# A change to a kernel

A Trainium2 kernel in raw Bass for eight cores. Each change is traced through the code before it is run; then its result is given, and at the end why.

## The inputs

From the reference program:

~~~python
D_MODEL = 2048
BATCH = 1
SEQ = 512
DEPTH = 2
N_A_LAYERS = DEPTH // 2
N_B_LAYERS = DEPTH - N_A_LAYERS
EPS = 1e-6
ROPE_THETA = 500000.0
Q_BLOCK = 128
NEG = -1e30
MLA_HEADS = 16
MLA_Q_LORA = 512
MLA_KV_LORA = 512
MLA_NOPE = 128
MLA_ROPE = 64
MLA_QK = MLA_NOPE + MLA_ROPE
MLA_V = 128
MLA_WIDTH = MLA_HEADS * MLA_V
MLA_IN = MLA_Q_LORA + MLA_KV_LORA + MLA_ROPE + MLA_WIDTH
SWA_HEADS = 32
SWA_KV_HEADS = 8
SWA_GROUP = SWA_HEADS // SWA_KV_HEADS
SWA_HEAD_DIM = 64
SWA_ROPE = SWA_HEAD_DIM // 4
SWA_WINDOW = 128
SWA_WIDTH = SWA_HEADS * SWA_HEAD_DIM
SWA_KV_WIDTH = SWA_KV_HEADS * SWA_HEAD_DIM
SWA_IN = 2 * SWA_WIDTH
kernel_name = 'yoco_mla_swa_sink_hybrid'
_drawn_inputs = setup_inputs
def setup_inputs(seed: int = 0) -> dict:
    key = jax.random.key(seed)
    ks = jax.random.split(key, 24)
    f32 = jnp.float32
    def w(k, shape, fan_in):
        return jax.random.normal(k, shape, f32) * (fan_in ** -0.5)
    def gain(k, shape):
        return 1.0 + 0.02 * jax.random.normal(k, shape, f32)
    nA, nB = N_A_LAYERS, N_B_LAYERS
    x = jax.random.normal(ks[0], (BATCH, SEQ, D_MODEL), f32)
    offsets = jax.random.randint(ks[1], (BATCH, 1), 0, 4096, dtype=jnp.int32)
    positions = offsets + jnp.arange(SEQ, dtype=jnp.int32)[None, :]
    return {
        'x': x,
        'positions': positions,
        'a_norm': gain(ks[2], (nA, D_MODEL)),
        'a_w_in': w(ks[3], (nA, D_MODEL, MLA_IN), D_MODEL),
        'a_q_latent_norm': gain(ks[4], (nA, MLA_Q_LORA)),
        'a_w_q_up': w(ks[5], (nA, MLA_Q_LORA, MLA_HEADS * MLA_QK), MLA_Q_LORA),
        'a_kv_latent_norm': gain(ks[6], (nA, MLA_KV_LORA)),
        'a_w_kv_up': w(ks[7], (nA, MLA_KV_LORA, MLA_HEADS * (MLA_NOPE + MLA_V)), MLA_KV_LORA),
        'a_q_head_norm': gain(ks[8], (nA, MLA_QK)),
        'a_k_head_norm': gain(ks[9], (nA, MLA_QK)),
        'a_w_o': w(ks[10], (nA, MLA_WIDTH, D_MODEL), MLA_WIDTH),
        'kv_norm': gain(ks[11], (D_MODEL,)),
        'kv_w': w(ks[12], (D_MODEL, 2 * SWA_KV_WIDTH), D_MODEL),
        'kv_k_head_norm': gain(ks[13], (SWA_HEAD_DIM,)),
        'b_norm': gain(ks[14], (nB, D_MODEL)),
        'b_w_in': w(ks[15], (nB, D_MODEL, SWA_IN), D_MODEL),
        'b_q_head_norm': gain(ks[16], (nB, SWA_HEAD_DIM)),
        'b_sinks': 0.5 * jax.random.normal(ks[17], (nB, SWA_HEADS), f32),
        'b_w_o': w(ks[18], (nB, SWA_WIDTH, D_MODEL), SWA_WIDTH),
    }
def setup_inputs(seed=0):
    import zlib
    import numpy as np
    out = dict(_drawn_inputs(seed))
    spreads = {}
    factors = {'a_norm': 8.0,
     'a_q_latent_norm': 8.0,
     'a_kv_latent_norm': 8.0,
     'a_q_head_norm': 8.0,
     'a_k_head_norm': 8.0,
     'kv_norm': 8.0,
     'kv_k_head_norm': 8.0,
     'b_norm': 8.0,
     'b_q_head_norm': 8.0,
     'b_sinks': 196.972}
    for name, (base, spread) in spreads.items():
        noise = np.random.default_rng([zlib.crc32(name.encode()), seed]).standard_normal(out[name].shape)
        drawn = base * np.exp(spread * noise) if base else spread * noise
        out[name] = __import__('jax').numpy.asarray(drawn.astype(out[name].dtype))
    for name, factor in factors.items():
        out[name] = (out[name] * factor).astype(out[name].dtype)
    return out
~~~

## The kernel

This version passes the check below. Parts that the changes do not touch are left out, as marked.

~~~python
from contextlib import ExitStack
import concourse.bass as bass
from concourse import mybir
import numpy as np
ALU = mybir.AluOpType
ACT = mybir.ActivationFunctionType
F32 = mybir.dt.float32
F32R = mybir.dt.float32r
BF16 = mybir.dt.bfloat16
I32 = mybir.dt.int32
AX_X = mybir.AxisListType.X
N_CORES = 8
P = 128
S = 512
D = 2048
KD = D // P
OWN = S // N_CORES
# ... lines 18 to 24 stand in the diff
TWO_PI = 2.0 * np.pi
MAGIC = 12582912.0
A_HEADS = 16
LORA = 512
KL = LORA // P
NOPE = 128
# ... lines 31 to 36 left out
A_GRP = 4
GROUPS_A = A_HEADS // A_GRP
TT = S // P
B_HEADS = 32
B_KV = 8
B_GRP = B_HEADS // B_KV
HD = 64
BH = 8
B_SCALE = HD ** -0.5
PAIRS_B = B_HEADS // 2
QW = B_HEADS * HD
# ... lines 48 to 54 stand in the diff
RING_A = 6
# ... lines 56 to 61 stand in the diff
    0, 128, 256, 384, 512, 640, 704, 706, 850, 994)
G_A, G_KV, G_B, G_QA, G_KVA, G_QN, G_KN, G_QR, G_KR, G_SINK, G_BK, G_BQ, G_END = (
# ... lines 64 to 70 left out
XK_UNITS, XK_CH = 8, 2
# ... lines 72 to 87 left out
    for _ in range(3):
# ... lines 89 to 92 left out
class Plan:
    def __init__(self):
        self.src, self.start = [], {}
        self.w_of, self.used, self.half = [], [], {}
        add = self.add
# ... lines 98 to 108 left out
        for w, (name, _) in enumerate(self.src):
# ... lines 110 to 116 left out
        self.before = [r - RING_A if r >= RING_A else None for r in range(count)]
        self.loads = [16 * (r // RING_A + 1) for r in range(count)]
        self.plain, self.place = [], {}
        for i in range(KVW_UNITS):
            self.plain += [("kvw", i), ("bin", i)]
        self.plain += [("bin", i) for i in range(KVW_UNITS, 16 * NB)]
# ... lines 123 to 131 stand in the diff
            self.w_of.append(len(self.w_of))
            index.append(len(self.src))
            self.src.append((name, len(index) - 1))
def trunk(nc, io):
    plan = Plan()
    with ExitStack() as ctx:
        base = (nc.sbuf_base + 31) // 32 * 32
        ctx.enter_context(nc.sbuf_tensor("arena", [P, ARENA // 4], F32))
        def place(offset, *buffers):
            made = []
            for name, shape, dt in buffers:
                width = int(np.prod(shape[1:])) * (2 if dt == BF16 else 4)
                made.append(nc.alloc_sbuf_tensor_at(name, shape, dt, offset=base + offset))
                offset += (width + 31) // 32 * 32
            assert offset <= ARENA - 64, (buffers[-1][0], offset)
            return *made, offset
# ... lines 148 to 160 left out
        low_a, _ = place(at_x - 4 * RING_A * UW, ("low_a", [P, RING_A, UW], F32R))
        ident, perm, ones = (cst[:, c:c + P] for c in (C_IDENT, C_PERM, C_ONES))
        stack = cst[:, C_STACK:C_INV]
        xk_hi, xk_lo, at_x1 = place(at_x, ("xk_hi", [P, KD, S], F32R), ("xk_lo", [P, KD, S], F32R))
        xk_raw, _ = place(at_x + 4 * KD * S, ("xk_raw", [P, KD, S], F32))
        qn, at_b, = place(at_x, ("qn", [P, A_HEADS, 2 * WIN], F32R))
        c_hi, c_lo, qr, v_tok, prob_t, end = place(
# ... lines 168 to 171 left out
        raw_b, end = place(at_b, ("raw_b", [P, RING_B, UW], F32))
        assert end <= at_x1
        raw_c, _ = place(at_x - 8 * RING_A * UW, ("raw_c", [P, LAST_A, UW], F32))
        xq, at_t = place(at_x1, ("xq", [P, 2, KD, WIN], F32R))
        kr_raw, kr0, krg, kr_t1, end = place(
            at_v, *((n, [P, S], F32) for n in ("kr_raw", "kr0", "krg", "kr_t1")))
        assert end <= at_x1
        k_hi, k_lo, k_tok, prob, end = place(
# ... lines 180 to 182 left out
        xkv, end = place(at_x1, ("xkv", [P, KD, WIN], F32))
        gate, cq_raw, at_th, = place(at_t, ("gate", [P, KD, WIN], F32), ("cq_raw", [P, KL, WIN], F32))
        sq_c, ckv, end = place(at_t, ("sq_c", [P, 2, S], F32), ("ckv", [P, KL, S], F32))
        assert end <= at_t + 4 * KD * WIN
        cq_sq, _ = place(at_th, ("cq_sq", [P, KL, WIN], F32))
        th, end = place(at_th, ("th", [P, KD // 2, WIN], F32))
# ... lines 189 to 195 stand in the diff
        kr_tok, kr_sq, q_raw, q_sq, q_g, rt1, rt2, rot, end = place(
            at_s, ("kr_tok", [P, TT, P], F32), ("kr_sq", [P, S], F32), ("q_raw", [P, Q_RING, WIN], F32),
            ("q_sq", [P, Q_RING, WIN], F32), ("q_g", [P, Q_RING, WIN], F32), ("rt1", [P, WIN], F32), ("rt2", [P, WIN], F32),
            ("rot", [P, 2, WIN], F32))
        k_sq, kr_h, kr_l, end = place(
            at_s + 4 * S, ("k_sq", [P, S], F32), ("kr_h", [P, 2, S], F32R), ("kr_l", [P, 2, S], F32R))
        pos_i, pos_f, angle, turn, red, fix, sines, cosines, end2 = place(
            at_s, ("pos_i", [P, TW], I32), *((n, [P, TW], F32) for n in (
                "pos_f", "angle", "turn", "red", "fix", "sines", "cosines")))
# ... lines 205 to 227 stand in the diff
        assert end <= at_t
        bank = [ctx.enter_context(nc.psum_tensor(f"bank{n}", [P, S], F32)) for n in range(8)]
        def sem(name):
            return ctx.enter_context(nc.semaphore(name))
        ld = [sem(f"ld{n}") for n in range(RING_A)]
        ld_b = [sem(f"ld_b{n}") for n in range(RING)]
        s_used_b = sem("s_used_b")
# ... lines 235 to 244 stand in the diff
        s_cqsq, s_cqn, s_cqh, s_cql = (sem(n) for n in ("s_cqsq", "s_cqn", "s_cqh", "s_cql"))
        s_sqc, s_cn, s_ch, s_cl = (sem(n) for n in ("s_sqc", "s_cn", "s_ch", "s_cl"))
        s_gm, s_th, s_gate = sem("s_gm"), sem("s_th"), sem("s_gate")
        s_red, s_sin, s_spr, s_tab, s_tabt, s_tabs = (sem(n) for n in (
            "s_red", "s_sin", "s_spr", "s_tab", "s_tabt", "s_tabs"))
        s_krg, s_krp, s_krrot, s_krt, s_krtok, s_krsq, s_krsum = (sem(n) for n in (
            "s_krg", "s_krp", "s_krrot", "s_krt", "s_krtok", "s_krsq", "s_krsum"))
        s_qsq, s_qg, s_qp, s_rot, s_qrh, s_qrl, s_qh, s_ql, s_qs, s_qsc, s_rqt, s_rqm, s_rqn = (sem(n) for n in (
            "s_qsq", "s_qg", "s_qp", "s_rot", "s_qrh", "s_qrl", "s_qh", "s_ql", "s_qs", "s_qsc", "s_rqt", "s_rqm", "s_rqn"))
        s_k, s_kc, s_kss, s_kmean, s_rk, s_ksc, s_ktr, s_kh, s_kd = (sem(n) for n in (
            "s_k", "s_kc", "s_kss", "s_kmean", "s_rk", "s_ksc", "s_ktr", "s_kh", "s_kd"))
        s_sc, s_max, s_exp, s_rden, s_pn = (sem(n) for n in ("s_sc", "s_max", "s_exp", "s_rden", "s_pn"))
        s_pt, s_pt_a, s_pt_d, s_pv, s_of, s_ogh, s_ogl = (sem(n) for n in (
            "s_pt", "s_pt_a", "s_pt_d", "s_pv", "s_of", "s_ogh", "s_ogl"))
        s_v, s_va, s_vd = sem("s_v"), sem("s_va"), sem("s_vd")
        s_x1sq, s_x1h, s_acc1, s_accd, s_x1t, s_x1tok, s_sum1, s_mean1, s_r1 = (sem(n) for n in (
            "s_x1sq", "s_x1h", "s_acc1", "s_accd", "s_x1t", "s_x1tok", "s_sum1", "s_mean1", "s_r1"))
        s_kvh, s_kt, s_vb, s_ktsq, s_ssk, s_rkb, s_kro, s_kdup, s_kbt, s_kbh, s_kbl = (sem(n) for n in (
            "s_kvh", "s_kt", "s_vb", "s_ktsq", "s_ssk", "s_rkb", "s_kro", "s_kdup", "s_kbt", "s_kbh", "s_kbl"))
        s_qsb, s_ssq, s_rqb, s_qro, s_qt, s_qsth, s_qstl = (sem(n) for n in ("s_qsb", "s_ssq", "s_rqb", "s_qro", "s_qt", "s_qsth", "s_qstl"))
        s_sb, s_nmxb, s_expb, s_pb, s_ptb, s_ptb_e, s_pvb = (sem(n) for n in (
            "s_sb", "s_nmxb", "s_expb", "s_pb", "s_ptb", "s_ptb_e", "s_pvb"))
        s_gt, s_thb, s_ogb, s_y = (sem(n) for n in ("s_gt", "s_thb", "s_ogb", "s_y"))
# ... lines 268 to 275 left out
        N_WO = N_PH + KD + Q_CHUNKS
# ... lines 277 to 283 stand in the diff
            return bank[7 * (1 - t % 2)] if g else bank[2 + t % 2]
# ... lines 285 to 292 left out
        def raw(r, n):
            return raw_a[:, plan.slot[r], 0:n]
        def high(r):
            return high_a[:, plan.slot[r], :]
        def low(r):
            return low_a[:, plan.slot[r], :]
# ... lines 299 to 305 stand in the diff
            return raw_c[:, slot + (n - RING_B) % 2 * RING_A, :]
        def used_b(name, i):
            return plan.place[name, i] + 1
        def unit(name, i):
            return plan.start[name][i]
        def used(r):
            return plan.used[plan.w_of[r]]
# ... lines 313 to 330 left out
        def tile_ready(engine, name, signal, g, t):
            if t < TT - 1:
                engine.wait_ge(signal, (TT - 1) * g + t + 1)
            else:
                engine.wait_ge(s_used, used(unit(name, 2 * g + 1)))
# ... lines 336 to 339 left out
        def end_gate(j):
            return split_end("gate", 2 * j + 1)
        def end_ckv(j):
            return split_end("ckv", 2 * j + 1)
# ... lines 344 to 350 stand in the diff
        def _(sp):
            sp.dma_start(gains[:, :], io["gains"]).then_inc(s_gains, 16)
            def residual(m):
# ... lines 354 to 371 stand in the diff
                squares[0] += 1
                if q >= SQ_RING:
                    sp.wait_ge(s_xsq, q - SQ_RING + 1)
                sp.dma_start(sq_raw[q % SQ_RING][:, :], io["xs"][q]).then_inc(ld_b[XK_UNITS + q % SQ_RING], 16)
            for r, (name, i) in enumerate(plan.src):
                before = plan.before[r]
                if before is not None:
                    sp.wait_ge(s_used, used(before))
                sp.dma_start(raw(r, UW), io[name][i]).then_inc(ld[plan.slot[r]], 16)
                if name == "ckv" and i < 2:
                    for n in range(XK_UNITS // 2 * i, XK_UNITS // 2 * (i + 1)):
                        sp.dma_start(xk_raw[:, XK_CH * n:XK_CH * n + XK_CH, :], io["xk"][n]).then_inc(ld_b[n], 16)
                if (name, i) == ("ckv", 2):
                    sp.dma_start(cst[:, :], io["consts"]).then_inc(s_cst, 16)
                    sp.dma_start(pos_i[:, :], io["pos"]).then_inc(s_pos, 16)
# ... lines 387 to 402 stand in the diff
                sp.dma_start(io["out"][:, g * S:(g + 1) * S], y[0:OWN, g, :]).then_inc(s_store, 16)
            sp.wait_ge(s_store, 16 * NB)
        @block.gpsimd
        def _(pool):
            chain = [0]
            def link(ins):
                chain[0] += 1
                ins.then_inc(s_chain_p, 1)
                pool.wait_ge(s_chain_p, chain[0])
            link(nc.gpsimd.memset(minus_half[:, :], -0.5))
            def inverse_root(dst, src, n):
                return nc.gpsimd.tensor_tensor(dst, src, minus_half[0:src.shape[0], 0:n], ALU.pow)
            def factors(n, tiles):
                pool.wait_ge(s_mean, n + 1)
                inverse_root(factor[:, n, 0:tiles], factor[:, n, 0:tiles], tiles).then_inc(s_pow, 1)
            def whole_turns(quarter):
                link(nc.gpsimd.tensor_scalar(turn[:, :], angle[:, :], 1.0 / TWO_PI, quarter, ALU.mult, ALU.add))
                link(nc.gpsimd.tensor_scalar(turn[:, :], turn[:, :], MAGIC, MAGIC, ALU.add, ALU.subtract))
                src = angle
                for piece in two_pi_parts():
                    link(nc.gpsimd.tensor_scalar(fix[:, :], turn[:, :], -piece, 1.0, ALU.mult, ALU.mult))
                    link(nc.gpsimd.tensor_tensor(red[:, :], fix[:, :], src[:, :], ALU.add))
                    src = red
# ... lines 426 to 436 left out
            link(nc.gpsimd.tensor_scalar(angle[:, :], pos_f[:, :], cst[:, C_INV:C_INV + 1], 1.0, ALU.mult, ALU.mult))
# ... lines 438 to 440 left out
            within_pi(0.25, cosines)
# ... lines 442 to 465 stand in the diff
                by = rk[:, g % 2, :, h % A_GRP].unsqueeze(2).to_broadcast([P, TT, P])
                nc.gpsimd.tensor_tensor(k_tok[:, :, at:at + NOPE], k_tok[:, :, at:at + NOPE], by, ALU.mult)
                nc.gpsimd.tensor_tensor(kr_s[:, h % 2, :, :], kr_tok[:, :, :], by, ALU.mult).then_inc(s_ksc, 1)
            def gated_low(h):
                pool.wait_ge(s_ogh, h + 1)
                nc.gpsimd.tensor_tensor(qn[:, h, WIN:2 * WIN], of[:, h % 2, :], qn[:, h, 0:WIN].bitcast(F32),
                                        ALU.subtract).then_inc(s_ogl, 1)
# ... lines 473 to 481 left out
            for h in range(A_HEADS):
                if h + 2 < A_HEADS:
                    scaled_keys(h + 2)
                for t, (at, rows, keys) in enumerate(Q_TILES):
                    pool.wait_ge(s_rden, 2 * h + t + 1)
                    v = prob[0:rows, h % 2, t, 0:keys]
# ... lines 488 to 490 left out
                    gated_low(h - 2)
# ... lines 492 to 498 stand in the diff
                else:
                    pool.wait_ge(s_acc1, j)
                    nc.gpsimd.tensor_tensor(acc_1[:, :], acc_1[:, :], x1_sq[:, j % 2, :], ALU.add).then_inc(s_acc1, 1)
            pool.wait_ge(s_acc1, KD)
# ... lines 503 to 508 stand in the diff
            inverse_root(rkb[:, :], ssk[:, :], 2 * B_KV).then_inc(s_rkb, 1)
            for g in range(NB):
                heads = slice(8 * g, 8 * g + 8)
                pool.wait_ge(s_ssq, g + 1)
                inverse_root(rqb[0:OWN, heads], ssq[0:OWN, heads], 8).then_inc(s_rqb, 1)
        @block.scalar
        def _(act):
# ... lines 516 to 521 left out
            done = [0]
            def split(r):
                name, i = plan.src[r]
                act.wait_ge(ld[plan.slot[r]], plan.loads[r])
                copy(high(r), raw(r, UW)).then_inc(s_hi, 1)
            def splits(end):
                while done[0] < end:
                    split(done[0])
                    done[0] += 1
            squared = [0]
            def input_squares(end):
                while squared[0] < end:
                    q = squared[0]
                    squared[0] += 1
                    act.wait_ge(ld_b[XK_UNITS + q % SQ_RING], 16 * (q // SQ_RING + 1))
# ... lines 537 to 573 left out
            def table_sines():
                for n, v in enumerate((sines, cosines)):
                    act.wait_ge(s_red, n + 1)
                    nc.scalar.activation(v[:, :], v[:, :], ACT.Sin).then_inc(s_sin, 1)
            def tables_out():
                act.wait_ge(s_spr, 2 * TAB_PARTS)
# ... lines 580 to 590 stand in the diff
            def head_pair_rotated(p):
# ... lines 592 to 623 left out
            for j in range(KD):
# ... lines 625 to 628 left out
                        latents_high(k)
# ... lines 630 to 637 stand in the diff
                    if i:
# ... lines 639 to 642 left out
                    if i >= 4 and i % 3 == 1:
# ... lines 644 to 650 stand in the diff
                    copy(k_tok[:, t, :], key_bank(g, t)[:, :])
# ... lines 652 to 657 stand in the diff
                    act.wait_ge(s_sc, 2 * h - 2)
# ... lines 659 to 661 left out
            def values(g):
# ... lines 663 to 669 stand in the diff
            splits(unit("kup", 0) + RING_A)
            values(0)
# ... lines 672 to 679 left out
            def probs_out(h):
                act.wait_ge(s_pt, 2 * h + 1)
# ... lines 682 to 687 left out
            keys_high(1)
# ... lines 689 to 711 stand in the diff
            gated_high(A_HEADS - 1)
            def own_tokens(m):
                act.wait_ge(s_x1t, m + 1)
                copy(x1_tok[0:OWN, m * S:(m + 1) * S], bank[4 + m % 2][OWN:P, :]).then_inc(s_x1tok, 1)
            def x1_parts(j):
# ... lines 717 to 719 left out
                square(x1_sq[:, j % 2, :], x1[:, j, :]).then_inc(s_x1sq, 1)
                copy(xkv[:, j, :], x1[:, j, :], gains[:, G_KV + j:G_KV + j + 1])
                copy(xb[:, j, :], x1[:, j, BAND:WIN], gains[:, G_B + j:G_B + j + 1]).then_inc(s_x1h, 1)
# ... lines 723 to 769 left out
            def stack_high(b):
                act.wait_ge(s_qt, b + 1)
                src = bank[4 + 2 * b][:, :].rearrange("p (h s) -> p h s", s=OWN)
# ... lines 773 to 831 left out
            for g in range(NB):
# ... lines 833 to 836 left out
                copy(tmp_q[0:OWN, g % 2, :], bank[n % 2][OWN:P, :]).then_inc(s_pa, 1)
        @block.vector
        def _(dve):
            chain = [0]
            def link(ins):
                chain[0] += 1
                ins.then_inc(s_chain_d, 1)
                dve.wait_ge(s_chain_d, chain[0])
# ... lines 845 to 849 left out
            def spread(n, rows):
# ... lines 851 to 853 left out
                for t, (a, b) in enumerate(rows):
                    ins = nc.vector.tensor_scalar(diag[a:b, t, a:b], ident[a:b, a:b], factor[a:b, n, t:t + 1], None,
                                                  ALU.mult)
# ... lines 857 to 866 stand in the diff
                    return
                rest(low(r), raw(r, UW), high(r)).then_inc(s_lo, 1)
            def splits(end):
                while done[0] < end:
                    split(done[0])
                    done[0] += 1
# ... lines 873 to 883 left out
            nc.vector.tensor_scalar(nsink[:, :], gains[:, G_SINK:G_SINK + PAIRS_B], -1.0, None,
                                    ALU.mult).then_inc(s_gain, 1)
            dve.wait_ge(s_gain, 1)
# ... lines 887 to 900 left out
            def query_mean():
                dve.wait_ge(s_sum, KL + 1)
                for e, (a, b) in enumerate(Q_ROWS):
                    t = TT - len(Q_ROWS) + e
                    ins = nc.vector.scalar_tensor_tensor(
# ... lines 906 to 914 left out
            def queries_scaled():
                dve.wait_ge(s_spread, F_Q + 1)
                for k in range(KL):
                    ins = nc.vector.scalar_tensor_tensor(
# ... lines 919 to 988 left out
            def gate_scaled(b):
                dve.wait_ge(s_pd, gates_at[8 * b + 7] + 1)
                v = gate[:, 8 * b:8 * b + 8, :]
# ... lines 992 to 998 stand in the diff
            def latents_low(k):
# ... lines 1000 to 1008 left out
            for j in range(KD):
# ... lines 1010 to 1018 left out
                join(gates_at[j], gate[:, j, :]).then_inc(s_pd, 1)
# ... lines 1020 to 1024 left out
                if j == 3:
                    dve.wait_ge(s_cqh, 1)
# ... lines 1027 to 1033 stand in the diff
                    queries_joined(i)
                    if i >= 2 and pair_of(i - 2) is None:
# ... lines 1036 to 1045 left out
            gate_scaled(1)
            rotate(PAIRS_A - 1)
# ... lines 1048 to 1054 stand in the diff
                        query_factors()
# ... lines 1056 to 1061 stand in the diff
                                               op0=ALU.mult, op1=ALU.add).then_inc(s_kmean, 1)
            def keys_low(h):
# ... lines 1064 to 1070 left out
            def values(g):
                for t in range(1, TT, 2):
                    value_tile(g, t)
# ... lines 1074 to 1077 left out
            def query_factors():
                dve.wait_ge(s_rqt, 1)
                for t, (at, rows, count) in enumerate(Q_TILES):
                    ins = nc.vector.tensor_copy(rq[0:rows, t, :], bank[6][0:rows, t * A_HEADS:(t + 1) * A_HEADS])
                ins.then_inc(s_rqm, 1)
# ... lines 1083 to 1089 stand in the diff
            keys_low(1)
            dve.wait_ge(s_rqn, 1)
            def maxima(h):
                for t, (at, rows, count) in enumerate(Q_TILES):
                    c = 2 * (h % 2) + t
                    dve.wait_ge(s_sc, 2 * h + t + 1)
                    if h >= 2 and t == 0:
                        dve.wait_ge(s_pt, 2 * h - 2)
# ... lines 1098 to 1107 left out
            def probs_out(h):
                dve.wait_ge(s_pt, 2 * h + 2)
# ... lines 1110 to 1112 left out
            def gated(h):
# ... lines 1114 to 1117 left out
                nc.vector.scalar_tensor_tensor(out=of[:, h % 2, :], in0=bank[6][:, 0:WIN], scalar=0.5,
# ... lines 1119 to 1142 stand in the diff
            gated(A_HEADS - 1)
            for j in range(KD):
                n = N_WO + j
                splits(end_wo(j))
                if j % 4 == 0:
                    dve.wait_ge(s_res[j // 4], 16)
                dve.wait_ge(s_used, out_count(n))
                link(nc.vector.tensor_tensor(x1[:, j, :], bank[n % 2][:, WIN:2 * WIN], x_res[:, j, :], ALU.add))
                nc.vector.tensor_tensor(x1[:, j, :], bank[n % 2][:, 0:WIN], x1[:, j, :], ALU.add).then_inc(s_pd, 1)
            def means():
                dve.wait_ge(s_sum1, 1)
                nc.vector.tensor_scalar(r1[:, :], bank[6][:, 0:2], 1.0 / D, EPS, ALU.mult, ALU.add).then_inc(s_mean1, 1)
# ... lines 1155 to 1228 left out
            def stack_low(b):
                dve.wait_ge(s_qsth, b + 1)
                src = bank[4 + 2 * b][:, :].rearrange("p (h s) -> p h s", s=OWN)
# ... lines 1232 to 1316 left out
        def _(pe):
# ... lines 1318 to 1339 left out
            def window_chunk(n, tiles, acts, before=lambda k: None):
                dst = out_bank(n)
                bank_free(n)
                for k, (r, at) in enumerate(tiles):
# ... lines 1344 to 1353 left out
                    last = k == len(tiles) - 1
# ... lines 1355 to 1375 left out
            def spread(n, dst, rows):
                pe.wait_ge(s_diag, n + 1)
                at = 0
# ... lines 1379 to 1437 left out
            def query_sums(i):
                pe.wait_ge(s_qsq, i + 1)
                if pair_of(i) is not None:
                    at = C_PAIR + A_HEADS - 2 * pair_of(i)
                else:
                    at = C_HEAD + A_HEADS - head_of(i)
# ... lines 1444 to 1505 left out
            def keys(g):
                def free(t):
                    if t == 1 and g:
                        pe.wait_ge(s_kd, 2 * A_GRP * g)
                    elif t == 0 and g:
                        pe.wait_ge(s_va, 2 * g)
                    elif t >= 2:
                        if g == 0 and t == 3:
                            query_factors()
                        pe.wait_ge(s_kc, TT * g + t - 1)
                tokens_group("kup", s_k, g, free, lambda t: key_bank(g, t))
            def values(g):
                def free(t):
                    if g == 0 and t < 2:
                        pe.wait_ge(s_pd, queries_at[-1] + 1)
                    elif t < 2:
                        pe.wait_ge(s_kc, TT * g + TT - (1 - t))
                        if t == 1:
                            pe.wait_ge(s_kd, 2 * (A_GRP * g + 3))
                    else:
                        if g == 0 and t == 3:
                            key_transposes(0)
                        pe.wait_ge(s_vd if t % 2 else s_va, 2 * g + 1)
                tokens_group("vup", s_v, g, free, lambda t: value_bank(g, t))
            def key_transposes(h):
# ... lines 1531 to 1533 left out
                at = h % A_GRP * NOPE
# ... lines 1535 to 1544 left out
            def scores(h):
# ... lines 1546 to 1549 left out
                for t, (at, rows, count) in enumerate(Q_TILES):
                    if h:
                        pe.wait_ge(s_max, 2 * h + t - 1)
                    dst = bank[2 + t][0:rows, 0:count]
# ... lines 1554 to 1573 left out
            def outputs(h):
# ... lines 1575 to 1580 left out
                for k in (0, 3, 1, 2):
                    first = 0 if k < 3 else OWN
# ... lines 1583 to 1633 left out
            def stream_sums():
                pe.wait_ge(s_accd, 1)
                pe.wait_ge(s_tabs, 1)
                nc.tensor.matmul(bank[6][:, 0:1], acc_1[:, 0:BAND], ones[:, 0:1], start=True, stop=True)
                nc.tensor.matmul(bank[6][:, 1:2], acc_own[:, :], ones[:, 0:1], start=True,
# ... lines 1639 to 1647 stand in the diff
                if i == 8:
# ... lines 1649 to 1668 left out
            def scores_b(r):
                for b in range(4):
# ... lines 1671 to 1677 left out
                    for q in range(2):
                        p = 8 * r + 2 * b + q
                        dst = bank[2 + b][:, q * WIN:(q + 1) * WIN]
# ... lines 1681 to 1685 left out
            def transposed_b(m):
# ... lines 1687 to 1694 left out
                for a in range(2):
                    for c in range(2):
                        at = a * 2 * P + c * P
                        mm = nc.tensor.transpose(probs_bank(m)[:, at:at + P],
                                                 p_b[:, 2 * m + a, c * OWN:c * OWN + P], ident)
                mm.then_inc(s_ptb, 1)
# ... lines 1701 to 1711 stand in the diff
                pe.wait_ge(s_pa, N_BIN + NB + g + 1 - KL - KD)
                pe.wait_ge(s_ptb_e, 7 + g // 2)
                for f in range(4):
                    at = (4 * g + f) % 8 * OWN
# ... lines 1716 to 1718 left out
            def keys_transposed(b):
# ... lines 1720 to 1722 left out
                else:
# ... lines 1724 to 1732 stand in the diff
                if b == 0:
# ... lines 1734 to 1824 left out
    for t, (at, rows, count) in enumerate(Q_TILES):
# ... lines 1826 to 1837 left out
def build(nc):
    io = {n: nc.dram_tensor(f"in_{n}", s, I32 if n == "pos" else F32, kind="ExternalInput").ap()
          for n, s in _SHAPES.items()}
    io["out"] = nc.dram_tensor("out", (OWN, D), F32, kind="ExternalOutput").ap()
# ... lines 1842 to 1879 left out
    for core in range(N_CORES):
# ... lines 1881 to 1890 left out
~~~

## The check

Each version is built for the chip and then run in the instruction-level simulator with its race detector on. The run must end, and the outputs must be finite and agree with the reference within bounds. A version can fail by a data race, a semaphore race, a deadlock, NaN or inf, wrong values, a read of memory that it has not written, or a refusal by the build. The simulator fills memory that was never written with NaN and refuses most reads of bytes that still belong to an earlier tile. The race detector takes semaphore waits and drains, with what follows from them, as order. Queue order serves between TensorE's matmuls and transposes, except in the row-tile case below; on another engine it does not order a compute instruction's write after an earlier compute instruction's read, whatever the distance. It also counts as data races, when nothing orders them, two engines on one PSUM bank and 32-partition quadrant, reads included; two matmuls from different row tiles of one tiling mode into one bank and quadrant; and two Pool instructions in which different Q7 cores both read or both write the same 16 partitions, the cores being counted from each operand's start partition. A wait on an engine's compute instruction covers its earlier compute instructions. Most reads of SBUF or PSUM bytes last written under another tensor's name are refused, padding included.

## Change 1, to the kernel above

~~~diff
--- before.py
+++ after.py
@@ -18,7 +18,7 @@
 BAND = 128
 WIN = OWN + BAND
 Q_TILES = ((0, OWN, S - P), (OWN, P, S))
-UNITS_BY_HEAD = {1: 8, 2: 10, 5: 12, 9: 14, 10: 16, 13: 18, 14: 20}
+FIRST_SPLIT, LAST_SPLIT = 2, 14
 EPS = 1e-6
 THETA = 500000.0
 NEG = -1e30
@@ -48,7 +48,6 @@
 KW = B_KV * HD
 NB = D // S
 KVW_UNITS = 16
-POOL_EVERY = 4
 UW = 1024
 G_RING = 3
 Q_RING = 4
@@ -56,6 +55,8 @@
 LAST_A = 2 * RING_A
 RING_B = 10
 RING = RING_B + LAST_A
+EXTRA_EARLY, EXTRA_LATE = 5, 3
+EXTRA = EXTRA_EARLY + EXTRA_LATE
 AHEAD = 3
 ARENA = 207 * 1024
 C_IDENT, C_PERM, C_ONES, C_COS, C_SIN, C_STACK, C_INV, C_HEAD, C_PAIR, C_END = (
@@ -123,9 +124,7 @@
         self.plain += [("wob", i) for i in range(8 * NB)]
         for u, source in enumerate(self.plain):
             self.place[source] = u
-        self.pool_low = [r >= self.start["wo"][0] + 2 * POOL_EVERY and r % POOL_EVERY == 0
-                         for r in range(len(self.src))]
-        self.low = [sum(self.pool_low[r] == self.pool_low[q] for q in range(r + 1)) for r in range(len(self.src))]
+        self.low = [r + 1 for r in range(len(self.src))]
     def add(self, name, count):
         index = self.start.setdefault(name, [])
         for _ in range(count):
@@ -189,7 +188,7 @@
         kr_s, end2 = place(at_th, ("kr_s", [P, 2, TT, P], F32))
         assert end2 <= end
         (tmp, r_q, diag, cos_t, sin_t, at_cq) = place(
-            end + 12 * S, ("tmp", [P, 3, WIN], F32), ("r_q", [P, WIN], F32),
+            end + 12 * S + 8 * WIN, ("tmp", [P, 3, WIN], F32), ("r_q", [P, WIN], F32),
             ("diag", [P, TT, P], F32), ("cos_t", [P, TAB], F32),
             ("sin_t", [P, TAB], F32))
         cq, of, at_s = place(at_cq, ("cq", [P, KL, 2 * WIN], F32R), ("of", [P, 2, WIN], F32))
@@ -205,23 +204,29 @@
         masks_f, end2 = place(end2, ("masks_f", [P, 2 * S + WIN], F32))
         sq_raw = [place(at, (f"sq_raw{n}", [P, UW], F32))[0]
                   for n, at in enumerate((at_th + 4 * KL * WIN, at_th + 4 * KL * WIN + 4 * UW, at_cq))]
-        x_res, x1, x1_tok, xb, x1_sq, acc_1, acc_own, kb_h, kb_l, kv_half, end = place(
-            at_t, ("x_res", [P, KD, WIN], F32), ("x1", [P, KD, WIN], F32), ("x1_tok", [P, D], F32),
+        x_res, x1_tok, at_e = place(at_t, ("x_res", [P, KD, WIN], F32), ("x1_tok", [P, D], F32))
+        x1, at_e2 = place(at_s, ("x1", [P, KD, WIN], F32))
+        xb, x1_sq, acc_1, acc_own, kb_h, kb_l, kv_half, end = place(
+            at_e + 12 * UW,
             ("xb", [P, KD, OWN], F32), ("x1_sq", [P, 2, WIN], F32), ("acc_1", [P, WIN], F32),
             ("acc_own", [P, 2 * OWN], F32), ("kb_h", [P, B_KV, WIN], F32R), ("kb_l", [P, B_KV, WIN], F32R),
             ("kv_half", [P, KW], F32))
+        at_late = at_x1 + 4 * KD * WIN
+        extra = [place(at, (f"extra{n}", [P, UW], F32))[0] for n, at in enumerate(
+            (at_e, at_e + 4 * UW, at_e + 8 * UW, at_cq + 4 * 2 * KL * WIN - 4 * UW, at_e2,
+             at_late, at_late + 4 * UW, at_late + 8 * UW))]
         v_b, kt, kt_sq, k_dup, kp, end = place(
             at_x, ("v_b", [P, 2, KW], F32), ("kt", [P, 2, KW], F32), ("kt_sq", [P, 2, KW], F32),
             ("k_dup", [P, 2, B_KV, 2, HD], F32), ("kp", [P, 4 * B_HEADS * BH], F32))
         assert end <= at_b
         pt_b, end = place(at_x + 4 * 2 * KW, ("pt_b", [P, PAIRS_B, 2, P], F32))
         assert end <= at_b
-        qt, tmp_q, q_sq_b, q_st, end = place(
-            at_t, ("qt", [P, QW], F32), ("tmp_q", [P, 2, S], F32), ("q_sq_b", [P, S], F32),
-            ("q_st", [P, PAIRS_B, 2, OWN], F32R))
-        assert end <= at_t + 2 * 4 * KD * WIN
+        qt, tmp_q, end = place(at_t, ("qt", [P, QW], F32), ("tmp_q", [P, 2, S], F32))
+        assert end <= at_e - 4 * D
+        q_sq_b, q_st, end = place(at_e, ("q_sq_b", [P, S], F32), ("q_st", [P, PAIRS_B, 2, OWN], F32R))
+        assert end <= at_e + 12 * UW
         og_b, _ = place(at_t, ("og_b", [P, KD, OWN], F32))
-        y, _ = place(at_t + 4 * (QW + 2 * S + S), ("y", [P, NB, S], F32))
+        y, _ = place(at_e + 4 * S, ("y", [P, NB, S], F32))
         p_b, g_tmp, th_b, h_b, end = place(
             at_x1, ("p_b", [P, PAIRS_B, WIN], F32), ("g_tmp", [P, G_RING, S], F32), ("th_b", [P, S], F32),
             ("h_b", [P, S], F32))
@@ -235,10 +240,10 @@
         s_pos, s_cst, s_gains, s_masks, s_store = (sem(n) for n in (
             "s_pos", "s_cst", "s_gains", "s_masks", "s_store"))
         s_res = [sem(f"s_res{n}") for n in range(4)]
-        s_hi, s_lo, s_lo_pool, s_used = sem("s_hi"), sem("s_lo"), sem("s_lo_pool"), sem("s_used")
+        s_hi, s_lo, s_used = sem("s_hi"), sem("s_lo"), sem("s_used")
         s_pa, s_pd = sem("s_pa"), sem("s_pd")
         s_chain_d, s_chain_p, s_xsq = sem("s_chain_d"), sem("s_chain_p"), sem("s_xsq")
-        s_gain = sem("s_gain")
+        s_gain, s_extra = sem("s_gain"), sem("s_extra")
         s_xh, s_xl = sem("s_xh"), sem("s_xl")
         s_sum, s_mean, s_pow, s_diag, s_spread, s_rq = (sem(n) for n in (
             "s_sum", "s_mean", "s_pow", "s_diag", "s_spread", "s_rq"))
@@ -277,7 +282,7 @@
         N_BIN = N_WO + KD
         N_WOB = N_BIN + 2 * NB
         def low_part(r):
-            return (s_lo_pool if plan.pool_low[r] else s_lo), plan.low[r]
+            return s_lo, plan.low[r]
         def key_bank(g, t):
             return bank[7 * (t % 2) if g == 0 else 7 * (1 - t % 2)]
         def value_bank(g, t):
@@ -299,7 +304,9 @@
         def last_a(n):
             return unit("wo", 2 * KD - RING_A + n // 2)
         def plain(u):
-            n = u % RING
+            if u < EXTRA:
+                return extra[u][:, :]
+            n = (u - EXTRA) % RING
             if n < RING_B:
                 return raw_b[:, n, :]
             slot = plan.slot[last_a(n - RING_B)]
@@ -344,7 +351,7 @@
         def end_qup(i):
             return split_end("qup", i // 2)
         def end_head(h):
-            return unit("kup", 0) + UNITS_BY_HEAD.get(h, 0)
+            return unit("kup", 0) + RING_A + max(0, min(h, LAST_SPLIT) - FIRST_SPLIT + 1)
         def end_wo(j):
             return split_end("wo", 2 * j + 1)
         @block.sync
@@ -354,18 +361,19 @@
                 sp.wait_ge(s_of, 4 * m + 4)
                 sp.dma_start(x_res[:, 4 * m:4 * m + 4, :], io["x_res"][:, 4 * m:4 * m + 4, :]).then_inc(s_res[m], 16)
             def load_plain(u):
-                if u >= RING:
+                v = u - EXTRA
+                if v >= RING:
                     sp.wait_ge(s_used_b, u - RING + 1)
-                elif u >= RING_B:
-                    sp.wait_ge(s_used, used(last_a(u - RING_B)))
-                elif u == 0:
+                elif v >= RING_B:
+                    sp.wait_ge(s_used, used(last_a(v - RING_B)))
+                elif v == 0:
                     sp.wait_ge(s_used, used(unit("vup", 2 * GROUPS_A - 1)))
-                elif u == 4:
+                elif v == 4:
                     sp.wait_ge(s_sc, 2 * A_HEADS)
-                elif u == 7:
+                elif v == 7:
                     sp.wait_ge(s_pv, A_HEADS)
                 name, i = plan.plain[u]
-                sp.dma_start(plain(u), io[name][i]).then_inc(ld_b[u % RING], 16)
+                sp.dma_start(plain(u), io[name][i]).then_inc(s_extra if v < 0 else ld_b[v % RING], 16)
             squares = [0]
             def load_squares():
                 q = squares[0]
@@ -387,16 +395,24 @@
                     sp.dma_start(masks_f[:, :], io["masks"]).then_inc(s_masks, 16)
                 for _ in range(SQUARES_AFTER.get(r, 0)):
                     load_squares()
+                if (name, i) == ("kup", 5):
+                    sp.wait_ge(s_sc, 1)
+                    for u in range(EXTRA_EARLY):
+                        load_plain(u)
                 if (name, i) == ("wo", RING_A - 1):
                     for m in range(3):
                         residual(m)
-                    for u in range(4):
-                        load_plain(u)
+                    for v in range(4):
+                        load_plain(EXTRA + v)
                 if name == "wo" and RING_A <= i < 2 * RING_A:
-                    load_plain(i - RING_A + 4)
+                    load_plain(EXTRA + i - RING_A + 4)
                     if i == RING_A:
                         residual(3)
-            for u in range(RING_B, len(plan.plain)):
+                if name == "wo" and 2 * RING_A <= i < 2 * RING_A + EXTRA_LATE:
+                    if i == 2 * RING_A:
+                        sp.wait_ge(s_pt, 2 * A_HEADS)
+                    load_plain(EXTRA_EARLY + i - 2 * RING_A)
+            for u in range(EXTRA + RING_B, len(plan.plain)):
                 load_plain(u)
             for g in range(NB):
                 sp.wait_ge(s_y, g + 1)
@@ -442,24 +458,19 @@
             factors(F_K, TT)
             factors(F_C, TT)
             factors(F_Q, 2)
-            done = [0]
-            def splits(end):
-                while done[0] < end:
-                    r = done[0]
-                    if plan.pool_low[r]:
-                        pool.wait_ge(s_hi, r + 1)
-                        nc.gpsimd.tensor_tensor(low(r), raw(r, UW), high(r).bitcast(F32),
-                                                ALU.subtract).then_inc(s_lo_pool, 1)
-                    done[0] += 1
-            def key_factors(g):
+            def key_factors(g, first, last):
                 pool.wait_ge(s_kmean, g + 1)
-                v = k_mean[:, :, :].rearrange("p t h -> p (t h)")
-                inverse_root(rk[:, g % 2, :, :].rearrange("p t h -> p (t h)"), v, TT * A_GRP).then_inc(s_rk, 1)
+                half = minus_half[:, 0:TT * (last - first)].rearrange("p (t h) -> p t h", t=TT)
+                nc.gpsimd.tensor_tensor(rk[:, g % 2, :, first:last], k_mean[:, :, first:last], half,
+                                        ALU.pow).then_inc(s_rk, 1)
             def scaled_keys(h):
                 g = h // A_GRP
                 if h % A_GRP == 0:
-                    key_factors(g)
-                    pool.wait_ge(s_rk, g + 1)
+                    key_factors(g, 0, 1)
+                    pool.wait_ge(s_rk, 2 * g + 1)
+                if h % A_GRP == 1:
+                    key_factors(g, 1, A_GRP)
+                    pool.wait_ge(s_rk, 2 * g + 2)
                 if h >= 2:
                     pool.wait_ge(s_ktr, 2 * h - 2)
                 at = h % A_GRP * NOPE
@@ -492,7 +503,6 @@
             gated_low(A_HEADS - 2)
             gated_low(A_HEADS - 1)
             for j in range(KD):
-                splits(end_wo(j))
                 pool.wait_ge(s_x1sq, j + 1)
                 if j == 0:
                     nc.gpsimd.tensor_copy(acc_1[:, :], x1_sq[:, 0, :]).then_inc(s_acc1, 1)
@@ -503,6 +513,7 @@
             for e in range(2):
                 ins = nc.gpsimd.tensor_copy(acc_own[:, e * OWN:(e + 1) * OWN], acc_1[:, BAND:WIN])
             ins.then_inc(s_accd, 1)
+            link(nc.gpsimd.memset(v_b[0:OWN, 1, :], 0.0))
             pool.wait_ge(s_mean1, 1)
             inverse_root(r1[:, :], r1[:, :], 2).then_inc(s_r1, 1)
             pool.wait_ge(s_ssk, 1)
@@ -580,11 +591,13 @@
                 for q in range(TAB_PARTS):
                     copy(sin_t[:, q * TW:(q + 1) * TW], bank[4 + q][:, 0:TW])
                     copy(cos_t[:, q * TW:(q + 1) * TW], bank[4 + q][:, TW:2 * TW]).then_inc(s_tab, 1)
-            def gate_tanh(b):
+            def gate_tanh(b, half):
                 act.wait_ge(s_gm, b + 1)
                 if b:
                     act.wait_ge(s_gate, 1)
-                nc.scalar.activation(th[:, :, :], gate[:, 8 * b:8 * b + 8, :], ACT.Tanh, scale=0.5).then_inc(s_th, 1)
+                at = 8 * b + 4 * half
+                nc.scalar.activation(th[:, 4 * half:4 * half + 4, :], gate[:, at:at + 4, :], ACT.Tanh,
+                                     scale=0.5).then_inc(s_th, 1)
             def latents_high(j):
                 act.wait_ge(s_cn, j + 1)
                 copy(c_hi[:, j, :], ckv[:, j, :]).then_inc(s_ch, 1)
@@ -630,8 +643,8 @@
                 if j == 3:
                     act.wait_ge(s_cqn, 1)
                     copy(cq[:, :, 0:WIN], cq_raw[:, :, :]).then_inc(s_cqh, 1)
-                if j == 9:
-                    gate_tanh(0)
+                if j in (9, 10):
+                    gate_tanh(0, j - 9)
                 for i in queries_after(j):
                     splits(end_qup(i))
                     second_half(queries_at[i])
@@ -644,7 +657,6 @@
                         head_pair_rotated(i // 3 - 1)
             queries_gained(Q_CHUNKS - 1)
             head_pair_rotated(PAIRS_A - 1)
-            gate_tanh(1)
             def keys(g):
                 for t in range(TT):
                     tile_ready(act, "kup", s_k, g, t)
@@ -652,6 +664,9 @@
                     if g or t:
                         act.wait_ge(s_kss, TT * g + t)
                     square(k_sq[:, :], key_bank(g, t)[:, :]).then_inc(s_kc, 1)
+                    if g == 0 and t < 2:
+                        splits(unit("kup", 0) + RING_A - 2 + t)
+                        gate_tanh(1, t)
             def keys_high(h):
                 act.wait_ge(s_ktr, 2 * h + 1)
                 if h >= 2:
@@ -663,7 +678,7 @@
                 for t in range(0, TT, 2):
                     tile_ready(act, "vup", s_v, g, t)
                     copy(v_tok[:, t, :], value_bank(g, t)[:, :]).then_inc(s_va, 1)
-            splits(unit("kup", 0) + RING_A - 1)
+            splits(unit("kup", 0) + RING_A - 3)
             act.wait_ge(s_cl, KL)
             act.wait_ge(s_ql, A_HEADS)
             keys(0)
@@ -689,23 +704,20 @@
             act.wait_ge(s_rqn, 1)
             for h in range(A_HEADS):
                 g = h // A_GRP
-                if h % A_GRP == A_GRP - 2:
-                    splits(end_head(h))
-                    if g + 1 < GROUPS_A:
-                        keys(g + 1)
+                if h % A_GRP == A_GRP - 2 and g + 1 < GROUPS_A:
+                    keys(g + 1)
                 if 1 < h + 1 < A_HEADS and (h + 1) % A_GRP < 2:
                     keys_high(h + 1)
                 probs(h)
                 if h >= 2:
                     gated_high(h - 2)
-                if h % A_GRP == 1:
-                    splits(end_head(h))
-                    if g:
-                        values(g)
+                if h % A_GRP == 1 and g:
+                    values(g)
                 if h:
                     probs_out(h - 1)
                 if h + 2 < A_HEADS and (h + 2) % A_GRP >= 2:
                     keys_high(h + 2)
+                splits(end_head(h))
             splits(unit("wo", RING_A - 1) + 1)
             gated_high(A_HEADS - 2)
             probs_out(A_HEADS - 1)
@@ -857,10 +869,8 @@
                 ins.then_inc(s_diag, 1)
             done = [0]
             def split(r):
+                dve.wait_ge(s_hi, r + 1)
                 name, i = plan.src[r]
-                if plan.pool_low[r]:
-                    return
-                dve.wait_ge(s_hi, r + 1)
                 if name == "ckv" and i >= 2 * KL:
                     src, both = (v.rearrange("p (k c) -> p k c", c=P)[:, :, ROPE:P] for v in (raw(r, UW), high(r)))
                     rest(both, src, both).then_inc(s_lo, 1)
@@ -992,7 +1002,7 @@
                 nc.vector.tensor_tensor(v, v, r_q[:, :].unsqueeze(1).to_broadcast([P, 8, WIN]),
                                         ALU.mult).then_inc(s_gm, 1)
             def gate_silu(b):
-                dve.wait_ge(s_th, b + 1)
+                dve.wait_ge(s_th, 2 * b + 2)
                 v = gate[:, 8 * b:8 * b + 8, :]
                 nc.vector.scalar_tensor_tensor(out=v, in0=th[:, :, :], scalar=1.0, in1=v, op0=ALU.add,
                                                op1=ALU.mult).then_inc(s_gate, 1)
@@ -1027,7 +1037,7 @@
                     rest(cq[:, :, WIN:2 * WIN], cq_raw[:, :, :], cq[:, :, 0:WIN]).then_inc(s_cql, 1)
                 if j == 8:
                     gate_scaled(0)
-                if j == 10:
+                if j == 11:
                     gate_silu(0)
                 for i in queries_after(j):
                     splits(end_qup(i))
@@ -1048,7 +1058,6 @@
             queries_low(Q_CHUNKS - 2)
             queries_low(Q_CHUNKS - 1)
             head_pair_low(PAIRS_A - 1)
-            gate_silu(1)
             def keys(g):
                 for t in range(TT):
                     if g == 0 and t == 2:
@@ -1056,6 +1065,10 @@
                     dve.wait_ge(s_kc, TT * g + t + 1)
                     nc.vector.tensor_reduce(k_ss[:, t, :], k_sq[:, :].rearrange("p (h d) -> p h d", d=NOPE), AX_X,
                                             ALU.add).then_inc(s_kss, 1)
+                    if g == 0 and t < 2:
+                        splits(unit("kup", 0) + RING_A - 2 + t)
+                    if g == 0 and t == 2:
+                        gate_silu(1)
                 dve.wait_ge(s_kss, TT * g + TT)
                 nc.vector.scalar_tensor_tensor(out=k_mean[:, :, :], in0=k_ss[:, :, :], scalar=1.0 / QK,
                                                in1=kr_mean[:, :].unsqueeze(2).to_broadcast([P, TT, A_GRP]),
@@ -1083,7 +1096,7 @@
             dve.wait_ge(s_qs, Q_CHUNKS)
             nc.vector.tensor_scalar(qsum[0:A_HEADS, :], bank[6][0:A_HEADS, 0:WIN], 1.0 / QK, EPS, ALU.mult,
                                     ALU.add).then_inc(s_qsc, 1)
-            splits(unit("kup", 0) + RING_A - 1)
+            splits(unit("kup", 0) + RING_A - 3)
             keys(0)
             splits(unit("kup", 0) + RING_A)
             first_values()
@@ -1119,24 +1132,21 @@
                                                in1=gate[:, h, :], op0=ALU.mult, op1=ALU.mult).then_inc(s_of, 1)
             for h in range(A_HEADS):
                 g = h // A_GRP
-                if h % A_GRP == A_GRP - 2:
-                    splits(end_head(h))
-                    if g + 1 < GROUPS_A:
-                        keys(g + 1)
+                if h % A_GRP == A_GRP - 2 and g + 1 < GROUPS_A:
+                    keys(g + 1)
                 maxima(h)
                 if 1 < h + 1 < A_HEADS and (h + 1) % A_GRP < 2:
                     keys_low(h + 1)
                 reciprocals(h)
                 if h >= 2:
                     gated(h - 2)
-                if h % A_GRP == 1:
-                    splits(end_head(h))
-                    if g:
-                        values(g)
+                if h % A_GRP == 1 and g:
+                    values(g)
                 if h:
                     probs_out(h - 1)
                 if h + 2 < A_HEADS and (h + 2) % A_GRP >= 2:
                     keys_low(h + 2)
+                splits(end_head(h))
             splits(unit("wo", RING_A - 1) + 1)
             gated(A_HEADS - 2)
             probs_out(A_HEADS - 1)
@@ -1639,9 +1649,13 @@
                                  stop=True).then_inc(s_sum1, 1)
             def landed(name, i):
                 u = plan.place[name, i]
-                n = u % RING - XK_UNITS
+                if u < EXTRA:
+                    pe.wait_ge(s_extra, 16 * EXTRA)
+                    return plain(u)
+                v = u - EXTRA
+                n = v % RING - XK_UNITS
                 first = 1 if n < 0 else len(range(n, SQUARES, SQ_RING)) if n < SQ_RING else 0
-                pe.wait_ge(ld_b[u % RING], 16 * (u // RING + 1 + first))
+                pe.wait_ge(ld_b[v % RING], 16 * (v // RING + 1 + first))
                 return plain(u)
             def kv_unit(i):
                 w = landed("kvw", i)
@@ -1701,11 +1715,11 @@
             def outputs_b(g):
                 pe.wait_ge(s_expb, 2)
                 pe.wait_ge(s_ptb_e, g + 1)
-                for e in range(2):
-                    dst = bank[4 + g // 4][e * HD:(e + 1) * HD, (g % 4) * P:(g % 4 + 1) * P]
-                    for c in range(2):
-                        mm = nc.tensor.matmul(dst, v_b[c * OWN:P, c, g * HD:(g + 1) * HD],
-                                              pt_b[c * OWN:P, 2 * g:2 * g + 2, c, e * OWN:(e + 1) * OWN],
+                for c in range(2):
+                    for e in range(2):
+                        dst = bank[4 + g // 4][e * HD:(e + 1) * HD, (g % 4) * P:(g % 4 + 1) * P]
+                        mm = nc.tensor.matmul(dst, v_b[:, c, g * HD:(g + 1) * HD],
+                                              pt_b[:, 2 * g:2 * g + 2, c, e * OWN:(e + 1) * OWN],
                                               start=c == 0, stop=c == 1)
                 mm.then_inc(s_pvb, 1)
             def gate_columns(g):
@@ -1724,9 +1738,9 @@
                     pe.wait_ge(s_mean1, 1)
                 for g in range(2):
                     for t in range(2):
-                        at, n = g * WIN + t * BAND, OWN if t else BAND
-                        mm = nc.tensor.transpose(bank[6 + b % 2][:, at:at + n], k_dup[0:n, t, 2 * b + g, :, :].rearrange(
-                            "p e d -> p (e d)"), ident[0:n, 0:n])
+                        at = g * WIN + t * BAND
+                        mm = nc.tensor.transpose(bank[6 + b % 2][:, at:at + P], k_dup[:, t, 2 * b + g, :, :].rearrange(
+                            "p e d -> p (e d)"), ident)
                 mm.then_inc(s_kbt, 1)
             def queries_transposed(b):
                 pe.wait_ge(s_qro, 2 * b + 2)
~~~

### Trace

1. The diff in order.
- `UNITS_BY_HEAD` becomes `FIRST_SPLIT, LAST_SPLIT`. `POOL_EVERY` goes, and `EXTRA` = 8 arrives.
- `low` becomes r+1. `s_lo_pool` goes, and `s_extra` arrives.
- `tmp` and everything after it move by 8*WIN = 1536 B. `x1`, `x1_tok`, `q_sq_b`, `q_st` and `y` move. Eight `extra` buffers appear.
- `plain`, `load_plain` and `landed` count from v = u - EXTRA. SP gains waits on `s_sc` and `s_pt`.
- Pool loses its splits, halves `key_factors`, and gains a memset of `v_b[0:OWN, 1, :]`.
- `gate_tanh` is halved, and block 1 moves into `keys(0)`. `gate_silu` moves too. Splits move to the end of each head.
- `outputs_b` swaps its loops and uses all rows. `keys_transposed` uses all 128 rows.

2. Splits. `end_head` gives 6 for h<2, then 7 at h=2, 10 at h=5, 13 at h=8, 14 at h=9, 17 at h=12 and 19 at h=14. With four units per group (kup, kup, vup, vup), the needs are: `keys(1)` at h=2, 6; `values(1)` at h=5, 8 (9 done); `keys(2)` at h=6, 10 (10 done); `values(2)` at h=9, 12 (13 done); `keys(3)` at h=10, 14 (14 done); `values(3)` at h=13, 16 (17 done). The exact cases are met because the split ends the previous head. The reverse direction: unit 12, split after h=8, needs unit 6 used, which happens in `values(1)` at h=5. Unit 18, after h=14, needs unit 12, used in `keys(3)` at h=10. No cycle. The unit order itself is in left-out lines.

3. `keys(0)`. ACT does square t=0, splits to +4, then `gate_tanh(1,0)`. DVE waits `s_kc` 1, reduces (`s_kss` 1), then waits for unit +3's `s_hi`. ACT's t=1 square waits `s_kss` 1, already signalled. At t=2 `gate_silu(1)` waits `s_th` 4, raised by ACT after t=1. Tanh 0 raises `s_th` to 2, which `gate_silu(0)` at j=11 awaits after ACT's j=9 and 10. `th` reuse is held by `s_gate` 1. This closes.

4. Does Pool write `kr_s`, on the same bytes as `th`, while `gate_silu(1)` reads? Pool first waits `s_kmean`, raised by a DVE instruction behind `gate_silu(1)`. The wait covers the earlier one.

5. `key_factors`. `rk` columns 0:1, then 1:4, use 4 and 12 columns of `minus_half`; the old call used 16. Waits are 2g+1 and 2g+2, matching two increments per group. The second half reads `k_mean` in `scaled_keys(4g+1)`. DVE overwrites `k_mean` in `keys(g+1)` at head 4g+2, after `keys_low(4g+3)`, whose transposes follow `s_ksc` of a later Pool step. Ordered.

6. Offsets from at_t: gate 0, cq_raw 12288, th 15360 to 21504, kr_s to 19456; tmp 29184, r_q 31488, diag 32256. at_e = 12288+8192 = 20480. Extras 0 to 2 cover 20480 to 32768, over the last 1024 B of th, the tail of the first `sq_raw` buffer and all of the second, then tmp, r_q and part of diag. Is any still live at `s_sc` 1? Scores of head 0 follow the DVE and ACT key parts, which sit behind `gate_silu(1)`, the joins and the spreads; PE's diag reads are earlier on PE. `kr_s` ends below 20480. Extra 3 is at_cq+2048 to 6144, inside cq, whose last use is the queries. Extra 4 is at_s+12288 to 16384; kr_l ends exactly at at_s+12288, and rt1, rt2, rot and the tail of q_g are finished.

7. Late extras: at_x1+12288 to 24576. SP waits `s_pt` 32, the last PE read of prob. It stands before the plain load at wo 12, whose own ring wait is on wo 6, so PE has left attention. xkv ends at at_x1+12288; g_tmp is written for chunks after kvw3 and bin3.

8. Later tenants. xb begins at at_e+12288 = 32768, as before, and acc_own ends at 39680. Extra 3 starts at at_cq+2048 = 36352+8*TAB, above 39680 for any TAB of 416 or more; two tables for 512 positions suggest that, though TAB is in a left-out line. `q_sq_b` and `q_st` lie over kvw0, bin0 and kvw1, consumed before chunk 0 of the queries finishes on PE. `y` still lies over `q_st`. `x1_tok` at 12288 to 20480 stays clear of qt and tmp_q, which end at 12288. `kb_l` may cover x1, but x1 was earlier overwritten by `q_sq_b` at the same stage, so its reads end sooner. The extra 1536 B of growth is small against a total that cannot be formed.

9. Counts. `s_extra` totals 8*16 = 128, and only the total is awaited, so no increment can stand in for another. v=22 waits `s_used_b` at u-21 = 9, the use of u=8, which is v=0, the same slot. `ld_b` uses v consistently. The final loop begins at u=18, v=10, after v=9 loaded at wo 11. SP's wait on `s_sc` 1 comes at kup 5, position 9; the scores of head 0 need positions up to 5. No deadlock.

10. `outputs_b`. e=0 writes partitions 0-63 and e=1 writes 64-127 of one bank. The Trainium skill's PSUM page limits a clearing matmul to the quadrants it writes, so c outermost does not break either sum. For c=1, rows 0:63 of v_b are now zero and pt_b comes from full 128-row transposes. The pt_b copies are left out.

11. Memset of v_b rows 0:64, bytes at_x+2048 to 4096, over qn. Pool waits `s_acc1` 16, behind `s_x1sq` 16, behind DVE's last x1 add, behind `s_used` of the last wo chunk: PE's qn reads are over. `link` completes it before `s_r1` and `s_rkb`, which the key path and then PE follow. DVE's own part is rows 64:128 as far as the old operand shows.

12. `keys_transposed`. g=0,t=1 writes columns 128:256; g=1,t=0 then rewrites 192:320, and PE writes land in issue order. g=1,t=1 ends at 448. Are k_dup rows 64:128 of t=1 written? Their writers are left out. The printed `inverse_root(rkb[:, :], ssk[:, :], 2 * B_KV)` reads all 128 rows of both t halves in the passing code, so the statistics cover those rows, which fits whole-height kt and k_dup writes. This supports the read without proving it.

13. Forecast: waits, counts and overlays close on the printed lines. The riskiest new access is the full-height read of `k_dup[:, 1]`; the best support is the whole-row use of `ssk`. If it failed, it would be as a read of unwritten or foreign bytes. A pass is expected.

Verdict before the run: it passes the check (chance of passing: 72 in 100).

### Result

The version passed the check. It also gave the right result on a Trainium2 chip.

## Why change 1 passed

A near version failed with a data race:

~~~text
RaceCondition: Single-core race (core 0)
READ(extra3_155) without proper synchronization with prior op WRITE(acc_1_147) which is Pool instruction #150, but this READ is only synchronized with Pool instructions through #145.
Prior Instruction I-943 :  PL TensorTensor wait:S[s_acc1]>=15 out=[dt.float32@acc_1_147_set:[[192, 128], [1, 192]]] in=[dt.float32@acc_1_147_set:[[192, 128], [1, 192]], dt.float32@x1_sq_146_set+192:[[384, 128], [1, 192]]] op=AluOpType.add  update:S[s_acc1]++1
[cut]
~~~

From that version to this one:

~~~diff
--- before.py
+++ after.py
@@ -189,5 +189,5 @@
         assert end2 <= end
         (tmp, r_q, diag, cos_t, sin_t, at_cq) = place(
-            end + 12 * S, ("tmp", [P, 3, WIN], F32), ("r_q", [P, WIN], F32),
+            end + 12 * S + 8 * WIN, ("tmp", [P, 3, WIN], F32), ("r_q", [P, WIN], F32),
             ("diag", [P, TT, P], F32), ("cos_t", [P, TAB], F32),
             ("sin_t", [P, TAB], F32))
~~~

The version holds because the early weight buffer `extra3` stays clear of the running sum of squares. SP fills `extra3` soon after `kup` 5, long before Pool writes `acc_1`.

Counted from `at_t`, `xb` starts at 32768. `acc_1` covers 38400 to 39168, and `acc_own` ends at 39680. `extra3` starts 2048 bytes into `cq`. With `end + 12 * S + 8 * WIN` that is 36352 + 8*TAB; without `8 * WIN` it is 34816 + 8*TAB. TAB is not printed, but the message can name this pair only if the two ranges share bytes, so in the near version 34816 + 8*TAB lies below 39168, and TAB below 544. A TAB of 512, for example, gives 40448 for the passing version and 38912 for the near one, and that near start lies inside `acc_1`.

The message names this pair: READ(extra3) against WRITE(acc_1), the Pool add that waits `s_acc1` >= 15, which is the last of the 16. The reader is synchronised only through Pool #145, while the write is #150. Its engine is cut; likely it is PE taking `bin` 1 through `landed`. `landed` waits `s_extra`, which counts loads and says nothing of Pool's sums.

The code's rule is that a preloaded buffer must share no bytes with anything written between its load and its last read. The added 1536 bytes remove this overlap. The near version's sums would also have overwritten loaded weights; no chip run of it is shown.

The trace in hindsight. Step 8 decided it: its limit, "for any TAB of 416 or more", recounts as (39680 - 36352) / 8 = 416, and the range it bounds, from `xb` to the end of `acc_own`, holds `acc_1`, which the near version hit and which the step does not name. Step 8 guesses TAB. It also leaves two overlays thin: with TAB at 512 `extra3` lies inside `kb_h`, which it does not mention, and `kb_l` over `x1` is argued from the old place of `q_sq_b`. Steps 2, 10 and 12 lean on left-out lines. The pass settles in the simulator the full-height read of `k_dup`, the zeroed rows of `v_b` and these overlays; the right result on the chip is separate evidence.

To carry over. When weights are loaded early into space borrowed from dead buffers, work out each borrowed range in bytes and compare it with every buffer written between the load and the last read, since a wait on the load's semaphore does not protect against those writes.
